# A change to a kernel

A Trainium2 kernel in Tile. Each change is traced through the code before it is run; then its result is given, and at the end why.

## The inputs

From the reference program:

~~~python
D_MODEL = 1024
BATCH = 1
SEQ = 512
DEPTH = 1
CTX_LEN = 256
GRID_W = 64
N_HEADS = 16
N_KV_HEADS = 4
GROUP = N_HEADS // N_KV_HEADS
HEAD_DIM = D_MODEL // N_HEADS
ATTN_WIDTH = N_HEADS * HEAD_DIM
KV_WIDTH = N_KV_HEADS * HEAD_DIM
WINDOW = 128
Q_BLOCK = 128
ROPE_BASE = 10000.0
CONV_WIDTH = D_MODEL
CONV_SIZE = 3
N_EXPERTS = 16
EXPERT_FF = D_MODEL
CAPACITY_FACTOR = 2
N_MOD = 6
IN_WIDTH = ATTN_WIDTH + 2 * KV_WIDTH + 3 * CONV_WIDTH + 2 * D_MODEL
EPS = 1e-6
NEG_INF = -1e30
CHUNK = 64
EXPAND = 2
E_A = EXPAND * D_MODEL // 2
E_B = EXPAND * D_MODEL // 2
A_GROUPS = 8
A_BLOCK = 128
B_GROUPS = 8
CONV_WIDTH_2 = 31
PLE_DIM = 256
NORM_EPS = 1e-6
LN_EPS = 1e-5
N_IN = 3 * E_A + 3 * E_B + 2 * D_MODEL
SPLIT_IDX = [E_A, 2 * E_A, 3 * E_A, 3 * E_A + E_B, 3 * E_A + 2 * E_B,
             3 * E_A + 3 * E_B, 3 * E_A + 3 * E_B + D_MODEL]
_drawn_inputs = setup_inputs
def setup_inputs(seed=0):
    out = dict(first_inputs(seed))
    for name, value in second_inputs(seed + 1).items():
        if name != "x":
            out[name + "_2"] = value
    return out
def setup_inputs(seed=0):
    import zlib
    import numpy as np
    out = dict(_drawn_inputs(seed))
    spreads = {}
    factors = {'ctx': 4.488,
     'b_mod': 2.902,
     'norm1_g': 6.328,
     'attn_sink': 8.0,
     'norm2_g': 28.949,
     'final_norm_g': 2.942,
     'b_in_2': 5.691,
     'a_ln_g_2': 22.746,
     'a_ln_b_2': 56.334,
     'a_bs_2': 8.874,
     'b_conv_b_2': 8.0,
     'b_gn_g_2': 16.178,
     'b_gn_b_2': 43.548,
     'ple_norm_g_2': 38.319,
     'c_ctx': 2.89}
    for name, (base, spread) in spreads.items():
        noise = np.random.default_rng([zlib.crc32(name.encode()), seed]).standard_normal(out[name].shape)
        drawn = base * np.exp(spread * noise) if base else spread * noise
        out[name] = jnp.asarray(drawn.astype(out[name].dtype))
    for name, factor in factors.items():
        out[name] = (out[name] * factor).astype(out[name].dtype)
    return out
~~~

## The kernel

This version passes the check below. Parts that the changes do not touch are left out, as marked.

~~~python
from contextlib import ExitStack
import numpy as np
import concourse.bass as bass
import concourse.tile as tile
from concourse import mybir
from concourse._compat import with_exitstack
F32 = mybir.dt.float32
F32R = mybir.dt.float32r
BF16 = mybir.dt.bfloat16
AF = mybir.ActivationFunctionType
OP = mybir.AluOpType
PSUM = bass.MemoryType.PSUM
T, D, L, HD, NE, CAP = 512, 1024, 256, 64, 16, 64
KT = D // 128
NT = T // 128
NEG = -1e30
# ... lines 17 to 25 left out
def _constants():
# ... lines 27 to 42 left out
    nxt = np.where(k <= q, 0.0, NEG).astype(np.float32)
    z = np.zeros((128, 128), np.float32)
    z2 = np.zeros((128, 256), np.float32)
    c[:, CL["mask"]] = np.concatenate([z2, prev, z, nxt, z2], 1)
# ... lines 47 to 50 left out
def tile_two_blocks(ctx: ExitStack, tc: tile.TileContext, a, out):
    nc = tc.nc
    ACT, DVE, PE, POOL, SP = nc.scalar, nc.vector, nc.tensor, nc.gpsimd, nc.sync
    ctx.enter_context(tc.manual_schedule())
    cp = ctx.enter_context(tc.tile_pool(name="cp", bufs=1))
# ... lines 56 to 77 left out
    def bank(name="pb", shape=(512,), dt=F32):
        return cur["ps"].tile([128] + list(shape), dt, name=name, tag="b")
# ... lines 80 to 90 left out
    xb = [big(f"x{i}", [2, D]) for i in range(2)]
    cb = big("ctx", [2, D])
    SP.dma_start(out=xb[0], in_=x_d[:, 0:2])
    for i, n in enumerate(("c", "c_ctx")):
# ... lines 95 to 103 left out
    for gi, g in enumerate(groups):
# ... lines 105 to 111 left out
    cw_rows, _ = rows("b_conv_w_2")
# ... lines 113 to 115 left out
    for d_, v in loads[:2]:
        ACT.dma_start(out=d_, in_=v)
# ... lines 118 to 132 left out
    def brows(tag, name, off=0, n=D, q=None):
        t_ = gp.tile([128, n], F32, name=tag + name, tag=tag)
# ... lines 135 to 141 left out
    def power(dst):
        POOL.tensor_tensor(dst, dst, mhalf.to_broadcast(list(dst.shape)), op=OP.pow)
# ... lines 144 to 149 left out
        p_ = bank()
        for i in range(n):
            PE.matmul(p_, zer[:, 0:128], zer, start=(i == 0), stop=(i == n - 1))
    def halves(w, *kind):
        return [(w[512 * h:512 * h + 512], 512 * n) + (kind if n and h else ()) for n in range(2) for h in range(2)]
    class Weights:
        def __init__(self, specs, allocs=None):
            self.allocs = {} if allocs is None else allocs
            self.specs, self.raw, self.parts = specs, {}, {}
            self.nd = self.ns = 0
        def load(self, upto):
            while self.nd <= min(upto, len(self.specs) - 1):
                w, c0 = self.specs[self.nd][:2]
# ... lines 163 to 168 left out
        def begin(self):
            while True:
# ... lines 171 to 173 left out
                kind = (self.specs[i] + (None,))[2]
# ... lines 175 to 187 left out
        def steps(self, i, n=4, lo_engine=None):
            if i < self.ns or i >= len(self.specs):
                return []
            st = []
            def step(j, second):
                if not st:
                    st.extend(self.begin())
                raw, hi, lo = st
                k = raw.shape[1] // n
                ks = slice(k * j, k * j + k)
                if second:
                    (lo_engine or DVE).tensor_tensor(lo[:, ks], raw[:, ks], hi[:, ks].bitcast(F32), op=OP.subtract)
                else:
                    ACT.activation(hi[:, ks], raw[:, ks], AF.Copy)
            return [lambda j=j: step(j // 2, j % 2) for j in range(2 * n)]
        def split(self, upto):
            while self.ns <= min(upto, len(self.specs) - 1):
                for f in self.steps(self.ns):
                    f()
        def get(self, i):
            if i not in self.parts and self.specs[i][2:] == ("raw",):
# ... lines 209 to 229 left out
        PE.matmul(ps, ah, bh, start=first, stop=False)
        PE.matmul(ps, ah, bl, start=False, stop=False)
        PE.matmul(ps, al, bh, start=False, stop=last)
    def gemm_ct(ps, w, m, xs, nk=KT):
        wh, wl = w
        ms = slice(m * 128, m * 128 + 128)
        for k in range(nk):
            mm3(ps, wh[:, k, ms], wl[:, k, ms], xs.hi(k), xs.lo(k), k == 0, k == nk - 1)
            yield
    def gemm_tc(ps, w, t, xs, nk=KT):
        wh, wl = w
        ts = slice(t * 128, t * 128 + 128)
        for k in range(nk):
            mm3(ps, xs.hi(k, ts), xs.lo(k, ts), wh[:, k], wl[:, k], k == 0, k == nk - 1)
            if k % 2:
                yield
    def run(gen):
        for _ in gen:
            pass
    RATE = 1.8
    class Filler:
# ... lines 251 to 254 left out
        def defer(self, steps, fn):
            self.late.append([steps, fn])
# ... lines 257 to 271 left out
        def share(self, rate):
            self.acc += rate
# ... lines 274 to 281 left out
        def run(self, gen):
            for _ in gen:
                self.tick()
    F = Filler()
    p_ = bank()
# ... lines 287 to 293 left out
        p_ = bank()
# ... lines 295 to 297 left out
        p_ = bank("pb", (256,))
# ... lines 299 to 305 left out
    def mod_cols(n, mr):
        p_ = bank("pb", (256,))
# ... lines 308 to 310 left out
        DVE.tensor_add(modc[:, c:c + 2, :], p_[:, 0:4].rearrange("p (a b) -> p a b", b=2),
                       column("b_mod", c, 2)[:, :, None].to_broadcast([128, 2, 2]))
# ... lines 313 to 318 left out
    def unit(t0, between=lambda: None):
# ... lines 320 to 322 left out
        rstd(rs[:, t0:t0 + 2], ss[:, t0:t0 + 2], D, 1e-6)
# ... lines 324 to 329 left out
    specs = [(w_in, 1024), (w_in, 1280), (w_in, 0)]
    mods = [(w_mod[512 * h:512 * h + 512], c, "raw") for c in (3072, 3584, 4096, 4608, 2048, 2560, 5120, 5632)
            for h in range(2)]
    for g in range(4):
        if g < 3:
            specs.append((w_in, 256 * (g + 1)))
        for c in (1536, 3584, 2560):
            specs.append((w_in, c + 256 * g))
            if len(mods) > 8:
                specs.append(mods.pop(0))
    for j in range(4):
        for p_ in ((w_in, 4608 + 256 * j), (w_pa1, 256 * j), (w_in, 5632 + 256 * j), (w_pc1, 256 * j)):
            specs.append(p_)
            if j in (1, 2):
                specs.append(mods.pop(0))
    specs += [(w_o1[512 * h:512 * h + 512], 512 * n) for h in range(2) for n in range(2)]
    W = Weights(specs)
    ci = [0]
    def nextw():
        i = ci[0]
        ci[0] += 1
        return i, W.get(i)
    W.load(0)
# ... lines 353 to 355 left out
    W.load(1)
# ... lines 357 to 361 left out
        p_ = bank()
# ... lines 363 to 369 left out
        p_ = bank("pb", (2, 256))
# ... lines 371 to 378 left out
    def gain1(k0):
        ks = slice(k0, k0 + 2)
        DVE.tensor_scalar(ga1[:, ks], modc[:, 8 + k0:10 + k0, :], 1.0, None, op0=OP.add)
        DVE.tensor_mul(ga1[:, ks], ga1[:, ks], column("norm1_g", k0, 2)[:, :, None].to_broadcast([128, 2, 2]))
# ... lines 383 to 389 left out
        DVE.tensor_scalar(l, t_, sc, sh, op0=OP.mult, op1=OP.add)
# ... lines 391 to 393 left out
        for p_ in banks:
# ... lines 395 to 424 left out
    st = W.steps(0)
    st.pop(0)()
    st.pop(0)()
# ... lines 428 to 433 left out
    wk = W.parts[0]
    kacc = [bank("ka") for _ in range(2)] + [kvc[:, 0:512]]
# ... lines 436 to 439 left out
    for f in st:
# ... lines 441 to 453 left out
    st1 = W.steps(1)
    unit(4, lambda: [st1.pop(0)() for _ in range(4)])
    for d_, v in loads[2:]:
        POOL.dma_start(out=d_, in_=v)
    wv = W.parts[1]
    vacc = [bank("va") for _ in range(2)] + [kvc[:, 512:1024]]
# ... lines 460 to 486 left out
    nextw(), nextw()
# ... lines 488 to 490 left out
    def rope(ps, t0):
        r = sp.tile([128, 2, 4, 64], F32, name="rope", tag="rope", bufs=1)
        s = sp.tile([128, 2, 4, 64], F32, name="ropes", tag="ropes", bufs=1)
        pv = ps.rearrange("p t (h d) -> p t h d", d=64)
        cs = C("cos").rearrange("p (t d) -> p t d", d=64)[:, t0:t0 + 2, None, :].to_broadcast([128, 2, 4, 64])
        DVE.tensor_mul(r, pv, cs)
# ... lines 497 to 499 left out
        for j in range(2):
            for h in range(2):
                DVE.tensor_mul(s5[:, j, :, h], p5[:, j, :, h, ::-1, :],
                               sn[:, t0 + j, None, h].to_broadcast([128, 4, 2, 16]))
# ... lines 504 to 507 left out
    def k_post(part):
# ... lines 509 to 511 left out
        k8 = kr.rearrange("p t h d -> p (t h) d")[:, :, None, :].to_broadcast([128, 8, 2, 64])
# ... lines 513 to 530 left out
    W.split(2)
# ... lines 532 to 536 left out
    W.load(3)
    sink8 = cp.tile([128, 16], F32, name="sink8")
    DVE.tensor_scalar(sink8, sink, 8.0, None, op0=OP.mult)
# ... lines 540 to 544 left out
    def ahead(nxt, step):
        if nxt and step >= lead[0]:
            nxt.pop(0)()
    def q_group(g):
        i, w = nextw()
        nxt = W.steps(i + 1)
# ... lines 551 to 562 left out
        for tp in range(2):
            pq = bank("pq", (2, 256))
            for j in range(2):
                for s, _ in enumerate(gemm_tc(pq[:, j], w, 2 * tp + j, hx)):
                    ahead(nxt, 8 * tp + 4 * j + s)
                    yield
# ... lines 569 to 573 left out
    def ct_chunk(xs, post, hooks=None):
        i, w = nextw()
        nxt = W.steps(i + 1)
        hooks = hooks or {}
        for m in range(2):
            p_ = bank()
            for s, _ in enumerate(gemm_ct(p_, w, m, xs)):
                ahead(nxt, 8 * m + s)
                for h in hooks.get(8 * m + s, ()):
                    h()
                yield
            post(m, p_)
    WIDE = [(t, h) for h in range(2) for t in range(NT)]
    DEEP = [(0, 0), (1, 0), (0, 1), (1, 1), (2, 0), (2, 1), (3, 0), (3, 1)]
    def tc512(xs, post, order, hooks=None, cut=False, split=True):
        ws, ps = {}, {}
        hooks = hooks or {}
        nxt = []
        for u, (t, h) in enumerate(order):
            if h not in ws:
                i, ws[h] = nextw()
                assert not nxt
                nxt = W.steps(i + 1) if split or not h else []
            pieces = 2 if cut and t == NT - 1 else 1
            if t not in ps:
                ps[t] = [bank() for c in range(pieces)]
            ts = slice(t * 128, t * 128 + 128)
            for c in range(pieces):
                cs = slice(c * 256, c * 256 + 256) if pieces > 1 else slice(0, 512)
                p_ = ps[t][c][:, 0:cs.stop - cs.start]
                for kk in range(4):
                    k = 4 * h + kk
                    mm3(p_, xs.hi(k, ts), xs.lo(k, ts), ws[h][0][:, kk, cs], ws[h][1][:, kk, cs], k == 0,
                        k == KT - 1)
                    if not c:
                        if nxt and (order is WIDE or u > 0 or kk):
                            r = 2 if order is DEEP and 1 not in ws else 1
                            for f in nxt[:r]:
                                f()
                            nxt = nxt[r:]
                        for f in hooks.get(4 * u + kk, ()):
                            f()
                if h:
                    post(t, cs, p_)
    def mod_hooks(h, dst, add, after):
        w = []
        def step(k):
            if not w:
                w.append(nextw()[1])
# ... lines 623 to 632 left out
    for i, (n, o) in enumerate((("b_mod", 3072), ("b_mod", 4096), ("norm2_g", 0))):
        v_ = bass.AP(tensor=a[n].tensor, offset=a[n].offset + o, ap=[[2, 128], [256, 4], [1, 2]])
        POOL.dma_start(out=bmp[:, 8 * i:8 * i + 8].rearrange("p (q k) -> p q k", k=2), in_=v_)
    def mod_columns(c, acc_):
        p_ = bank("pb", (4,))
        for j in range(4):
            cs = slice(256 * (j // 2) + j % 2, 256 * (j // 2) + 256, 2)
            PE.matmul(p_[:, j:j + 1], acc_[:, cs], onec, start=True, stop=True)
# ... lines 641 to 663 left out
    class Block:
# ... lines 665 to 706 left out
        def values(self):
# ... lines 708 to 710 left out
            for kk in range(nk + 1):
# ... lines 712 to 718 left out
                yield
# ... lines 720 to 726 left out
    def order():
        n = 0
        for g in range(4):
            if g < 3:
                yield q_group(g + 1)
            for post in conv_posts(g):
# ... lines 733 to 737 left out
                yield ct_chunk(hx, post, hooks)
# ... lines 739 to 748 left out
    for n, new in enumerate(blocks):
# ... lines 750 to 761 left out
        for _ in vals:
# ... lines 763 to 768 left out
    gp = ctx.enter_context(tc.tile_pool(name="gp", bufs=1, reuse_waits="tile"))
# ... lines 770 to 773 left out
    cur["ps"] = pb.enter_context(tc.tile_pool(name="psB", bufs=8, space=PSUM, reuse_waits="tile"))
# ... lines 775 to 778 left out
    one = gp.tile([128, 128], F32, name="one")
    DVE.memset(one, 1.0)
    def gate_start(tag, off):
        g_ = gp.tile([128, D], F32, name=tag, tag=tag)
        DVE.memset(g_, 0.0)
        ACT.dma_start(out=g_[0:1], in_=bass.AP(tensor=a["b_mod"].tensor, offset=a["b_mod"].offset + off,
                                               ap=[[0, 1], [1, D]]))
        return g_
    def gate_row(dst):
        p_ = bank()
        PE.matmul(p_, one, dst, start=True, stop=True)
# ... lines 790 to 800 left out
    elist = [(wmats[w][e][256 * q:256 * q + 256], 2, D) for p in range(8) for w in range(3)[:2 if p == 7 else 3]
# ... lines 802 to 807 left out
    def eload(tags):
        for tag in tags.split():
            i = len(etiles)
            if i < len(elist) and not (tag == "wr" and i >= len(elist) - 14):
                w, k, nc_ = elist[i]
                if tag == "X":
                    t_ = [gp.tile([128, D], F32, name="ewa", tag="g1b"),
                          cp.tile([128, CL["cmask"].start - nc0], F32, name="ewb", tag="cst2")[:, 0:D]]
# ... lines 816 to 825 left out
    for j in range(4):
# ... lines 827 to 837 left out
        for q, (xs, post) in enumerate(((hx, gate), (os_, proj_a), (hx, gate), (ys_, proj_c))):
# ... lines 839 to 849 left out
    xr = [big(f"xr{i}", [2, D]) for i in range(2)]
    W.load(len(specs) - 2)
# ... lines 852 to 855 left out
    def half(n):
        return slice(n * 512, n * 512 + 512)
# ... lines 858 to 864 left out
    def router_prep():
        p_ = bank("pb", (16,))
        for k in range(KT):
            PE.matmul(p_, sh2[:, k:k + 1].to_broadcast([128, 128]), wr_[:, k], start=(k == 0), stop=(k == KT - 1))
        DVE.tensor_scalar(rb, p_, -1.0, None, op0=OP.mult)
        DVE.scalar_tensor_tensor(wr_, wr_, -1.0, ga2[:, :, None].to_broadcast([128, KT, 16]), op0=OP.mult, op1=OP.mult)
    aff = gp.tile([128, NT, 32], F32, name="aff")
    DVE.memset(aff, 0.0)
    DVE.tensor_copy(aff[:, :, 16], C("tok"))
    x1_d = dp.tile([T, D], F32, name="x1_d")
# ... lines 875 to 877 left out
    lg = gp.tile([128, NT, 16], F32, name="lg")
# ... lines 879 to 882 left out
    tri_ = cp.tile([128, 512], BF16, name="tri_", tag="sT")
    tri, ones = tri_[:, 0:128], tri_[:, 128:256]
    ge = tri_[:, 256:384].rearrange("p (t c) -> p t c", t=NT)
    DVE.tensor_scalar(tri, C("mask")[:, 256:384], 0.0, None, op0=OP.is_equal)
# ... lines 887 to 889 left out
    def post_x1(t, s_, pv):
        DVE.tensor_mul(pv, pv, g1b[:, s_])
        DVE.tensor_add(xrow(t, s_), pv, xrow(t, s_))
    xTs = {}
    def half_T(t, n):
        p_ = bank("pT", (4, 128))
# ... lines 896 to 899 left out
        for sq in (late, not late):
            if sq:
                ACT.activation(tops, xrow(t, half(n)), AF.Square, accum_out=sq1[:, t, n:n + 1])
            else:
                ACT.activation(xTs[t], p_, AF.Copy)
    def rms(t):
        DVE.tensor_add(s1(t), sq1[:, t, 0:1], sq1[:, t, 1:2])
        rstd(s1(t), s1(t), D, 1e-6)
# ... lines 908 to 921 left out
        DVE.scalar_tensor_tensor(l, l, s1(t), rb, op0=OP.mult, op1=OP.add)
# ... lines 923 to 929 left out
    pw_d = dp.tile([128, NT, D], F32, name="pw_d")
    pw = {}
    def pw_load():
        pw["p"] = big("pk", [2, NT * 256])
        pw["w"] = big("wpl", [2, D])
# ... lines 935 to 943 left out
    def pw_tile(i):
        t, n = i // 2, i % 2
        p_ = bank("pw")
        for k in range(2):
            PE.matmul(p_, pw["p"][:, 1, k * 512 + t * 128:k * 512 + t * 128 + 128], pw["w"][:, k, half(n)],
                      start=(k == 0), stop=(k == 1))
            yield
        if t == 3:
            o = tops if n else affT
            ACT.activation(o, p_, AF.Copy)
            POOL.dma_start(out=pw_d[:, t, half(n)], in_=o)
        else:
            o = pw["p"][:, 0] if t == 2 else xe[:, t].rearrange("p k c -> p (k c)")
            ACT.activation(o[:, half(n)], p_, AF.Copy)
            if n:
                POOL.dma_start(out=pw_d[:, t], in_=o)
        yield
    sums = {}
    def out_quarter(u, n, h, hooks):
        i, w = nextw()
        nxt = W.steps(i + 1) if u < 3 else []
        for t in range(NT):
# ... lines 966 to 968 left out
            for kk in range(4):
                k = 4 * h + kk
                mm3(sums[n, t], mg.hi(k, ts), mg.lo(k, ts), w[0][:, kk], w[1][:, kk], k == 0, k == KT - 1)
                for f in nxt[:2]:
                    f()
                nxt = nxt[2:]
                for f in hooks.get(16 * u + 4 * t + kk, ()):
                    f()
            if h:
                post_x1(t, half(n), sums[n, t])
# ... lines 979 to 1018 left out
        DVE.max(out=m8, in_=a0)
# ... lines 1020 to 1040 left out
    PE.transpose(rt[:, 0, 0:16], thr.to_broadcast([16, 128]), ident[:16, :16])
    th = rt[:, 0, None, 0:16].to_broadcast([128, NT, 16])
# ... lines 1043 to 1045 left out
    PE.matmul(cnt, tri, ge, start=True, stop=False)
    for t in range(NT - 1):
        PE.matmul(cnt[:, t + 1:], ones, ge[:, t, None, :].to_broadcast([128, NT - 1 - t, 32]), start=False, stop=False)
    for t in range(NT):
        PE.matmul(cnt[:, :, 16:32], ones, ge[:, t, None, 0:16].to_broadcast([128, NT, 16]), start=False,
                  stop=(t == NT - 1))
    DVE.tensor_tensor(pp, ge, cnt, op=OP.mult)
    post = gp.tile([128, NT, 32], F32, name="post", tag="post")
# ... lines 1054 to 1058 left out
    def onehot(p):
        Gu[p] = tmp("Gu", (NT, 128))
        DVE.tensor_tensor(Gu[p].rearrange("p t (e s) -> p t e s", e=2),
                          C("iota")[:, None, None, :].to_broadcast([128, NT, 2, 64]),
                          post[:, :, 2 * p:2 * p + 2, None].to_broadcast([128, NT, 2, 64]), op=OP.is_equal)
    onehot(0)
    Gs = tmp("Gs", (NT, 128))
    DVE.tensor_mul(Gs, Gu[0], aff[:, :, 17:18].to_broadcast([128, NT, 128]))
# ... lines 1067 to 1076 left out
    def gates(p):
        p_ = bank("pg", (18,))
        for t in range(NT):
            PE.matmul(p_, Gu[p][:, t], aff[:, t, 0:18], start=(t == 0), stop=(t == NT - 1))
        if p:
            DVE.tensor_copy(ix[:, p:p + 1], p_[:, 16:17])
            DVE.tensor_copy(sl[:, p:p + 1], p_[:, 17:18])
        for e in range(2):
            es = slice(64 * e, 64 * e + 64)
            DVE.tensor_copy(gt_[es, p:p + 1], p_[es, 2 * p + e:2 * p + e + 1])
        if p:
            r = xe[:, p % 2].rearrange("p k c -> p (k c)")
            POOL.indirect_dma_start(out=r, out_offset=None, in_=x1_d,
                                    in_offset=bass.IndirectOffsetOnAxis(ap=ix[:, p:p + 1], axis=0))
            ACT.activation(r, r, AF.Copy, scale=sl[:, p:p + 1])
    def slots(p, n):
        r = xe[:, p % 2].rearrange("p k c -> p (k c)")
        p_ = bank("pg", (4, 128))
        for i in range(4):
            PE.transpose(p_[:, i], r[:, dcol(4 * n + i)], ident)
        for i in range(4):
            k = 4 * n + i
            DVE.tensor_scalar(xe[:, p % 2, k], p_[:, i], ga2[:, k:k + 1], sh2[:, k:k + 1], op0=OP.mult, op1=OP.add)
    GT = []
    def slots_T(p):
        if not p:
            GT.append(big2("GT", [4, 512], F32R))
        p_ = bank("pg", (512,))
        for t in range(NT):
            PE.transpose(p_[:, t * 128:t * 128 + 128], Gu[p][:, t], ident)
        ACT.activation(GT[0][:, p % 4], p_, AF.Copy)
    def pair_gemm(ps, i0, lhs, side=()):
        for q in range(4):
            for f in side[q:q + 1]:
                f()
            tiles = [etiles[i0 + 2 * q + e][0] for e in range(2)]
            for kk in range(2):
                k = 2 * q + kk
                for n in range(2):
                    for e in range(2):
                        PE.matmul(ps[64 * e:64 * e + 64, n], lhs(k, e), tiles[e][kk][:, n * 512:n * 512 + 512],
                                  start=(k == 0), stop=(k == KT - 1), tile_position=(0, 64 * e))
            for i in range(i0 + 2 * q, i0 + 2 * q + 2):
                if i not in (5, 9, 19):
                    eload(etiles[i][1])
    ybuf = {}
    def combine_half(p, t, n):
        p_ = bank("pg")
        lhs = GT[0][:, p % 4, t * 128:t * 128 + 128]
        if p == 7 and n:
            PE.matmul(p_, lhs.bitcast(F32), ylast, start=True, stop=True)
        else:
            PE.matmul(p_, lhs, ybuf[p][:, 0, n * 512:n * 512 + 512], start=True, stop=False)
            PE.matmul(p_, lhs, ybuf[p][:, 1, n * 512:n * 512 + 512], start=False, stop=True)
        DVE.tensor_add(xrow(t, half(n)), p_, xrow(t, half(n)))
    def combine(p, ts):
        for t in ts:
            for n in range(2):
                combine_half(p, t, n)
    def put_y(p, py, ns=(0, 1)):
        yt = {}
        for n in ns:
            yt[n] = tmp("yt")
            DVE.scalar_tensor_tensor(yt[n], py[n] if type(py) is list else py[:, n], gt_[:, p:p + 1], g2b[:, half(n)], op0=OP.mult, op1=OP.mult)
            ACT.activation(ybuf[p][:, 0, half(n)], yt[n], AF.Copy)
        for n in ns:
            DVE.tensor_sub(ybuf[p][:, 1, half(n)], yt[n], ybuf[p][:, 0, half(n)].bitcast(F32))
    ae = cp.tile([128, NT, 2], F32, name="ae")
    sq4 = cp.tile([128, NT, 2, 2], F32, name="sq4")
    xf = []
    def xrow2(t, s=slice(None)):
        return xf[t // 2][:, t % 2, s]
    def x2_half(t, n, tile_):
        combine_half(7, t, n)
        DVE.tensor_mul(xrow2(t, half(n)), xrow(t, half(n)), fng[:, half(n)])
        for i, row in enumerate((xrow, xrow2)):
            ACT.activation(tile_("sqx"), row(t, half(n)), AF.Square, scale=D ** -0.5,
                           accum_out=sq4[:, t, n, i:i + 1])
    w2 = a["w_in_2"][0]
    U0, V0, ZA0, AB0, AG0, ZB0, GA0, GB0 = (i * D for i in range(8))
# ... lines 1157 to 1163 stand in the diff
        specs += [(w2, GA0 + 256 * j), (a["w_pa_2"][0], 256 * j)]
    specs += [(w2, GB0 + 256 * j) for j in range(4)]
    specs += [(w2, ZB0 + 256 * j) for j in range(4)]
    specs += [(a["w_pb_2"][0], 256 * j) for j in range(4)]
    specs += halves(a["w_out_2"][0], "mx") + halves(a["w_ple_gate_2"][0])
    W = Weights(specs, {"mx": lambda sh: (big3("wxh", sh, F32R), big("wxl", sh, F32R))})
    ci[0] = 0
    lead[0] = 1
    cmat = identr
    rsel = None
    for p in range(8):
        i0 = 24 * p
        def xlhs(k, e):
            return xe[:, p % 2, k, 64 * e:64 * e + 64]
        pa_ = bank3("pa_")
        side = []
        if p == 0:
            side = [lambda k=k: gather(*k) for k in ((0, 1, 2), (3, 4), (5, 6), (7,))]
        else:
            side = [lambda: None] + [lambda t=t: combine(p - 1, t) for t in ((0,), (1,), (2, 3))]
        pair_gemm(pa_, i0, xlhs, side)
        hb = big("hb", [2, D])
        for n in range(2):
            ACT.activation(hb[:, 0, n * 512:n * 512 + 512], pa_[:, n], AF.Silu)
        pu = bank3("pu")
        side = [lambda: gates(p + 1) if p < 7 else None, lambda: gates(0) if not p else None]
        pair_gemm(pu, i0 + 8, xlhs, side)
        for n in range(2):
            DVE.tensor_mul(hb[:, 0, n * 512:n * 512 + 512], pu[:, n], hb[:, 0, n * 512:n * 512 + 512])
        slots_T(p)
        for n in range(2):
            p_ = bank("pg", (4, 128))
            for i in range(4):
                PE.transpose(p_[:, i], hb[:, 0, dcol(4 * n + i)], ident)
            d_ = hb[:, 1, n * 512:n * 512 + 512].rearrange("p (a b) -> p a b", b=128)
            if n:
                DVE.tensor_copy(d_, p_)
            else:
                ACT.activation(d_, p_, AF.Copy)
        if p < 6:
            onehot(p + 2)
        side = []
        if p < 7:
            slots(p + 1, 0)
            side = [lambda: None, lambda: slots(p + 1, 1)]
        if p == 5:
            fng = gp.tile([128, D], F32, name="fng", tag="g1b")
            cst3 = cp.tile([128, CL["cmask"].start - nc0], F32, name="cst3", tag="cst2")
            ACT.dma_start(out=fng, in_=brow("final_norm_g", 0, D))
        py = bank3("py")
        def hlhs(k, e):
            return hb[:, 1, k * 128 + 64 * e:k * 128 + 64 * e + 64]
        if p < 7:
            pair_gemm(py, i0 + 16, hlhs, side)
            ybuf[p] = big("yb", [2, D], F32R)
            put_y(p, py)
            continue
        i0 += 16
        W.load(1)
        py = [py[:, 0], bank3("py1")[:, 0]]
        xf.extend(big(f"xf{i}", [2, D]) for i in range(2))
        strip = gp.tile([128, 128], F32R, name="strip", tag="post")
        rsel = strip[0:64, 96:104]
        DVE.tensor_scalar(strip, ident, 0.0, None, op0=OP.mult)
        for z in range(2):
            DVE.tensor_scalar(strip[:, 31 + 32 * z:32 + 32 * z], ident[:, 0:1], 0.0, 1.0 / 128, op0=OP.mult, op1=OP.add)
        DVE.tensor_add(rsel, ident[0:64, 0:8], ident[0:64, 32:40])
        DVE.tensor_scalar(cmat, ident, -1.0 / 128, None, op0=OP.add)
        ybuf[p] = big("yb", [2, D], F32R)
        for n in range(2):
            for q, (k0, nk) in enumerate(lasts[n]):
                if n and q == 2:
                    for t in range(2):
                        x2_half(t, 0, tmp)
                if n and q == 3:
                    for t in range(2, NT):
                        x2_half(t, 0, tmp)
                tiles = [etiles[i0 + e][0] for e in range(2)]
                i0 += 2
                for k in range(k0, k0 + nk):
                    for e in range(2):
                        PE.matmul(py[n][64 * e:64 * e + 64], hlhs(k, e), tiles[e][k - k0], start=(k == 0),
                                  stop=(k == KT - 1), tile_position=(0, 64 * e))
            if n:
                ylast = hb[:, 0, half(1)]
                DVE.scalar_tensor_tensor(ylast, py[1], gt_[:, p:p + 1], g2b[:, half(1)], op0=OP.mult, op1=OP.mult)
            else:
                put_y(p, py, [n])
    pc.close()
    pq2.close()
    cv = ctx.enter_context(tc.tile_pool(name="cv", bufs=9, reuse_waits="tile"))
    bp3 = ctx.enter_context(tc.tile_pool(name="bp3", bufs=4, reuse_waits="tile"))
    tq = ctx.enter_context(tc.tile_pool(name="tq", bufs=3, reuse_waits="tile"))
    cur["ps"] = ctx.enter_context(tc.tile_pool(name="psD", bufs=8, space=PSUM, reuse_waits="tile"))
    def big3(name, shape, dt=F32):
        return bp3.tile([128] + shape, dt, name=name, tag="B3")
# ... lines 1260 to 1282 stand in the diff
        DVE.scalar_tensor_tensor(ae[:, t, 0:1], sq4[:, t, 0, 0:1], 1e-6, sq4[:, t, 1, 0:1], op0=OP.add, op1=OP.add)
        DVE.tensor_add(ae[:, t, 1:2], sq4[:, t, 0, 1:2], sq4[:, t, 1, 1:2])
        DVE.scalar_tensor_tensor(ae[:, t, 1:2], ae[:, t, 0:1], 1e-6, ae[:, t, 1:2], op0=OP.mult, op1=OP.add)
        power(ae[:, t])
    def x2_diag(t):
        DVE.tensor_scalar(dg[:, t], ident, ae[:, t, 1:2], None, op0=OP.mult)
    def xf_row(t):
        ACT.activation(xrow2(t), xrow2(t), AF.Copy, scale=ae[:, t, 0:1])
    w0 = W.steps(0)
    def w0_do(n):
        for _ in range(n):
            w0.pop(0)()
    hT = {}
    def h2_T(t, k):
        if not t:
            hT[k] = bank("hT", (NT, 128))
        PE.matmul(hT[k][:, t], xrow2(t, slice(k * 128, k * 128 + 128)), dg[:, t], start=True, stop=True)
    def h2_put(k):
        p_ = hT.pop(k).rearrange("p a b -> p (a b)")
        g_ = column("norm_g_2", k)
        ACT.activation(h2.hi(k), p_, AF.Copy, scale=g_)
        DVE.scalar_tensor_tensor(h2.lo(k), p_, g_, h2.hi(k).bitcast(F32), op0=OP.mult, op1=OP.subtract)
    K0 = 6
    for t in range(NT):
        x2_half(t, 1, lambda name: jk)
        if t:
# ... lines 1309 to 1314 stand in the diff
            h2_T(t, k)
    x2_stats(NT - 1)
    x2_diag(NT - 2)
    for k in range(K0):
        h2_T(NT - 2, k)
    w0_do(2)
    x2_diag(NT - 1)
    for k in range(K0):
        h2_T(NT - 1, k)
        h2_put(k)
        if k in (1, 3):
            w0_do(2)
    def first_chunk(post):
        i, (wh, wl) = 0, W.parts[0]
        ci[0] = 1
        ps = [bank() for m in range(2)]
        nxt = W.steps(1)
        for k in range(KT):
            if k == 6:
                W.parts.pop(0)
            for z, (w_, x_) in enumerate(((wh, h2.hi), (wl, h2.hi), (wh, h2.lo))):
                for m in range(2):
                    PE.matmul(ps[m], w_[:, k, m * 128:m * 128 + 128], x_(k), start=(k == 0 and z == 0),
                              stop=(k == KT - 1 and z == 2))
            if k in (1, 2):
                for t in range(NT):
                    h2_T(t, k + 5)
                h2_put(k + 5)
            if k == 3:
                w0_do(2)
            if k > 3:
                for f in nxt[:2]:
                    f()
                nxt = nxt[2:]
        for m in range(2):
            post(m, ps[m])
    wsb = big3("wsb", [2, 8, 128])
    wsT = big3("wsT", [2, 8, 128])
    cmk = cst3[:, D + 192:D + 320]
    def spatial_load():
        POOL.dma_start(out=wsb[:, 0], in_=a["a_ws_2"][0].rearrange("g i j -> i g j"))
        POOL.dma_start(out=wsb[:, 1].rearrange("p a b -> p (a b)"), in_=brow("a_bs_2", 0, D))
        POOL.dma_start(out=cmk, in_=a["consts"][:, CL["cmask"]])
        POOL.dma_start(out=bvb, in_=brow("b_in_2", V0, D))
    def spatial_mask():
        DVE.tensor_mul(wsb[:, 0], wsb[:, 0], cmk[:, None, :].to_broadcast([128, 8, 128]))
    def spatial_T(n):
        p_ = bank("pT", (4, 128))
        for g in range(4):
            PE.transpose(p_[:, g], wsb[:, 0, 4 * n + g], ident)
        ACT.activation(wsT[:, 0, 4 * n:4 * n + 4], p_, AF.Copy)
    def spatial_bias(n):
        p2 = bank("pT", (4, 128))
        PE.matmul(p2, one, wsT[:, 0, 4 * n:4 * n + 4], start=True, stop=True)
        for g in range(4):
            DVE.scalar_tensor_tensor(wsT[:, 1, 4 * n + g], p2[:, g], column("a_ln_b_2", 4 * n + g),
                                     wsb[:, 1, 4 * n + g], op0=OP.mult, op1=OP.add)
    bhooks = {0: ({}, {}), 1: ({}, {1: [spatial_mask], 6: [lambda: spatial_T(0)], 9: [lambda: spatial_T(1)],
                                    11: [lambda: spatial_bias(0)], 14: [lambda: spatial_bias(1)]}),
              2: ({}, {4 * t: [lambda t=t: xf_row(t)] for t in range(NT)}), 3: ({}, {})}
    BG = []
    def bg(n):
        while n > 0 and BG:
            for f in BG.pop(0):
                if f:
# ... lines 1380 to 1391 stand in the diff
        ACT.activation(gsp[:, 0], src, AF.Copy)
        POOL.tensor_tensor(gsp[:, 1], src, gsp[:, 0].bitcast(F32), op=OP.subtract)
    def conv_tap(ct, k):
        def f():
            if k == 0:
                co[ct] = cv.tile([128, 512], F32, name="co", tag="cv")
                DVE.tensor_scalar(co[ct], cin[ct][:, 0:512], ctap(0, ct), column("b_conv_b_2", ct), op0=OP.mult,
                                  op1=OP.add)
            else:
                DVE.scalar_tensor_tensor(co[ct], cin[ct][:, k:k + 512], ctap(k, ct), co[ct], op0=OP.mult, op1=OP.add)
        return f
    def gn_center(ct):
        p_ = bank()
        for z in range(2):
            PE.matmul(p_, cmat, gsp[:, z], start=(z == 0), stop=(z == 1))
        sq = tm("sq")
        ACT.activation(sq, p_, AF.Square)
        ACT.activation(co[ct], p_, AF.Copy)
        sqs[ct] = sq
    sqs = {}
    def gn_var(ct):
        for z in range(2):
            PE.matmul(pvar[:64], strip[:, 31 - ct:95 - ct], gsp[:, z], start=(ct == 0 and z == 0),
                      stop=(ct == 7 and z == 1))
    def gn_steps(ct):
        return [lambda: gn_split(co[ct]), lambda: gn_center(ct), lambda: gn_split(sqs.pop(ct)), lambda: gn_var(ct)]
    def conv_bg(ct):
        gn = dict(zip((2, 7, 11, 16), gn_steps(ct - 1))) if ct else {}
        for k in range(31):
            BG.append([conv_tap(ct, k), gn.get(k)])
    for j in range(4):
        sg = {}
        def post_g(m, p_):
            sg[m] = tm("sg")
            ACT.activation(sg[m], p_, AF.Sigmoid, bias=column("b_in_2", (AG0 // 128) + 2 * j + m))
        def post_ab(m, p_):
            ct = 2 * j + m
            cin[ct] = cv.tile([128, 542], F32, name="cin", tag="cv")
            DVE.memset(cin[ct][:, 0:30], 0.0)
            DVE.scalar_tensor_tensor(cin[ct][:, 30:542], p_, column("b_in_2", (AB0 // 128) + ct), sg[m], op0=OP.add,
                                     op1=OP.mult)
            conv_bg(ct)
        if j:
            run_bg(ct_chunk(h2, post_g, bhooks[j][0]), 0.55)
        else:
            spatial_load()
# ... lines 1438 to 1445 stand in the diff
            DVE.bn_aggr(mv[:, t], st[:, t].rearrange("p a b -> p (a b)"))
        rstd(vr[:, 0], mv[:, :, 1], 1, 1e-5)
    def v_shift():
        DVE.scalar_tensor_tensor(vr[:, 1], mv[:, :, 0], -1.0, vr[:, 0], op0=OP.mult, op1=OP.mult)
    def v_norm(t):
        r = v[t // 2][:, t % 2]
        ACT.activation(r, r, AF.Identity, bias=vr[:, 1, t:t + 1], scale=vr[:, 0, t:t + 1])
    vhooks = {0: [v_stats], 3: [v_shift]}
    for t in range(NT):
        vhooks[5 + 3 * t] = [lambda t=t: v_norm(t)]
    def mix(names):
        n = [0]
        def f(name, shape, dt=F32):
            n[0] += 1
            return (big3 if names[n[0] - 1] else big)(name, shape, dt)
        return f
    ya = Split("ya", 512, mix((1, 1, 0, 0)))
    ug = big3("ug", [4, 512])
    for j in range(4):
        def post_u(m, p_):
            ct = 2 * j + m
            ACT.activation(ug[:, ct % 4], p_, AF.Gelu_apprx_tanh, bias=column("b_in_2", ct))
        def mixed(m):
            ct = 2 * j + m
            u_ = ug[:, ct % 4]
            pm = bank("pm", (4, 128))
            for n in range(4):
                PE.matmul(pm[:, n], v[n // 2][:, n % 2, ct * 128:ct * 128 + 128], wsT[:, 0, ct], start=True, stop=True)
            t_ = tm()
            tv = t_.rearrange("p (n i) -> p n i", n=4)
            DVE.scalar_tensor_tensor(tv, pm, column("a_ln_g_2", ct),
                                     wsT[:, 1, ct][:, None, :].to_broadcast([128, 4, 128]), op0=OP.mult, op1=OP.add)
            DVE.tensor_mul(u_, u_, t_)
        def post_z(m, p_):
            ct = 2 * j + m
            t_ = tm()
            ACT.activation(t_, p_, AF.Silu, bias=column("b_in_2", (ZA0 // 128) + ct))
            DVE.tensor_mul(t_, t_, ug[:, ct % 4])
            ya.put(ct, t_)
        run_bg(ct_chunk(h2, post_u, {} if j else vhooks), 0.5)
        run_bg(ct_chunk(h2, post_z, {3: [lambda: mixed(0)], 6: [lambda: mixed(1)]}), 0.5)
    ma = [big(f"ma{i}", [4, 512]) for i in range(2)]
    for j in range(4):
        def post_ga(m, p_):
            ct = 2 * j + m
            ACT.activation(ma[ct // 4][:, ct % 4], p_, AF.Sigmoid, bias=column("b_in_2", (GA0 // 128) + ct))
        def post_pa(m, p_):
            ct = 2 * j + m
            DVE.tensor_mul(ma[ct // 4][:, ct % 4], p_, ma[ct // 4][:, ct % 4])
        run_bg(ct_chunk(h2, post_ga), 0.65)
        run_bg(ct_chunk(ya, post_pa), 0.65)
    gb = [big3(f"gb{i}", [4, 512]) for i in range(2)]
    for j in range(4):
        def post_gb(m, p_):
            ct = 2 * j + m
            ACT.activation(gb[ct // 4][:, ct % 4], p_, AF.Sigmoid, bias=column("b_in_2", (GB0 // 128) + ct))
        if j < 3:
            run_bg(ct_chunk(h2, post_gb), 0.75)
    bg(10000)
    def gn_rstd():
        rv = tm("rv")[0:64]
        DVE.tensor_scalar(rv, pvar[:64], 1e-5, None, op0=OP.add)
        ACT.activation(rv, rv, AF.Sqrt)
        DVE.reciprocal(rv, rv)
        ACT.activation(rvs, rv, AF.Copy)
        DVE.tensor_sub(rvs[32:64], rv[32:64], rvs[32:64].bitcast(F32))
    rvs = cv.tile([64, 512], F32R, name="rvs", tag="cv")
    gl = gn_steps(7)
    run(ct_chunk(h2, post_gb, {1: [gl[0]], 4: [gl[1]], 6: [gl[2]], 10: [gl[3]], 13: [gn_rstd]}))
    yb = Split("yb", 512, mix((1, 1, 0, 0)))
    for j in range(4):
        def hn(m):
            ct = 2 * j + m
            pr = bank("pr")
            PE.matmul(pr, rsel[:, ct:ct + 1].to_broadcast([64, 128]), rvs, start=True, stop=True)
            DVE.tensor_mul(co[ct], pr, co[ct])
            ACT.activation(co[ct], co[ct], AF.Silu, bias=column("b_gn_b_2", ct), scale=column("b_gn_g_2", ct))
        def post_zb(m, p_):
            ct = 2 * j + m
            t_ = tm()
            ACT.activation(t_, p_, AF.Silu, bias=column("b_in_2", (ZB0 // 128) + ct))
            DVE.tensor_mul(t_, t_, co[ct])
            yb.put(ct, t_)
        hooks = {3: [lambda: hn(0)], 6: [lambda: hn(1)]}
        run(ct_chunk(h2, post_zb, hooks))
# ... lines 1531 to 1547 left out
    def norm3(t):
# ... lines 1549 to 1551 left out
        x3r[t] = [cv.tile([128, 512], F32, name="x3r", tag="cv") for _ in range(2)]
        for n in range(2):
            DVE.scalar_tensor_tensor(x3r[t][n], xrow2(t, half(n)), r, plg[:, half(n)], op0=OP.mult, op1=OP.mult)
# ... lines 1555 to 1562 left out
    def post_x3(n, t, cs, p_):
        DVE.tensor_add(xrow2(t, half(n)), p_, xrow2(t, half(n)))
        ACT.activation(tm("jk"), xrow2(t, half(n)), AF.Square, scale=D ** -0.5, accum_out=sq2[:, t, n:n + 1])
    tc512(m2, lambda *x: post_x3(0, *x), WIDE)
    x4 = Split("x4", 512, mix((1, 1, 0, 0)))
    tc512(m2, lambda *x: post_x3(1, *x), DEEP,
          {14: [lambda: norm3(0)], 18: [lambda: norm3(1)], 20: [lambda: put_x3(0)], 26: [lambda: norm3(2)],
           28: [lambda: put_x3(1)]})
    pwt = [big(f"pw{i}", [2, D]) for i in range(2)]
# ... lines 1572 to 1574 left out
    def gate_x4(cs, p_):
        t_ = tm()[:, 0:cs.stop - cs.start]
        ACT.activation(t_, p_, AF.Sigmoid)
        return t_
    def add_x4(t, cs, t_):
        DVE.tensor_mul(t_, pwt[t // 2][:, t % 2, cs], t_)
        DVE.tensor_add(xrow2(t, cs), t_, xrow2(t, cs))
    def square_x4(t, cs, i):
        ACT.activation(tm("jk")[:, 0:cs.stop - cs.start], xrow2(t, cs), AF.Square, scale=D ** -0.5,
                       accum_out=sq3[:, t, i:i + 1])
    def finish(t):
# ... lines 1586 to 1590 left out
        DVE.scalar_tensor_tensor(xrow2(t, half(1)), xrow2(t, half(1)), r, fgb[:, half(1)], op0=OP.mult, op1=OP.mult)
        SP.dma_start(out=out_d[:, t, half(1)], in_=xrow2(t, half(1)))
        ACT.activation(xrow2(t, half(0)), xrow2(t, half(0)), AF.Copy, scale=r)
        SP.dma_start(out=out_d[:, t, half(0)], in_=xrow2(t, half(0)))
    def post_x4a(t, cs, p_):
        t_ = gate_x4(cs, p_)
        add_x4(t, cs, t_)
        square_x4(t, cs, 0)
        DVE.tensor_mul(xrow2(t, cs), xrow2(t, cs), fgb[:, cs])
    def post_x4b(t, cs, p_):
        cs = slice(512 + cs.start, 512 + cs.stop)
        t_ = gate_x4(cs, p_)
        if t < NT - 1:
            add_x4(t, cs, t_)
            square_x4(t, cs, 1)
            if t < NT - 2:
                finish(t)
        elif cs.stop < D:
            finish(t - 1)
            add_x4(t, cs, t_)
        else:
            square_x4(t, slice(512, 768), 1)
            add_x4(t, cs, t_)
            square_x4(t, cs, 2)
            finish(t)
    tc512(x4, post_x4a, WIDE, {3: [lambda: put_x3(2)], 7: [lambda: put_x3(3)]})
    tc512(x4, post_x4b, DEEP, None, True, False)
# ... lines 1618 to 1622 left out
def kernel(**inputs):
# ... lines 1624 to 1630 left out
    out = nc.dram_tensor("out", (1, T, D), F32, kind="ExternalOutput").ap()
# ... lines 1632 to 1635 left out
~~~

## The check

Each version is built for the chip and then run in the instruction-level simulator with its race detector on. The run must end, and the outputs must be finite and agree with the reference within bounds. A version can fail by a data race, a semaphore race, a deadlock, NaN or inf, wrong values, a read of memory that it has not written, or a refusal by the build. The simulator fills memory that was never written with NaN and refuses most reads of bytes that still belong to an earlier tile. Tile gives a tile its slot at its first write; tiles of one tag take their slots in the order in which the code first writes them, while other ready work may be reordered; a deadlock over slots is found when the kernel is built. The race detector takes semaphore waits and drains, with what follows from them, as order. Queue order serves between TensorE's matmuls and transposes, except in the row-tile case below; on another engine it does not order a compute instruction's write after an earlier compute instruction's read, whatever the distance. It also counts as data races, when nothing orders them, two engines on one PSUM bank and 32-partition quadrant, reads included; two matmuls from different row tiles of one tiling mode into one bank and quadrant; and two Pool instructions in which different Q7 cores both read or both write the same 16 partitions, the cores being counted from each operand's start partition. A wait on an engine's compute instruction covers its earlier compute instructions. Most reads of SBUF or PSUM bytes last written under another tensor's name are refused, padding included.

## Change 1, to the kernel above

~~~diff
--- before.py
+++ after.py
@@ -1157,7 +1157,7 @@
     specs = []
     for j in range(4):
         specs += [(w2, AG0 + 256 * j), (w2, AB0 + 256 * j)]
-    specs += [(w2, V0 + 256 * j) for j in range(4)]
+    specs += halves(w2[:, V0:V0 + D])
     for j in range(4):
         specs += [(w2, U0 + 256 * j), (w2, ZA0 + 256 * j)]
     for j in range(4):
@@ -1260,23 +1260,14 @@
     def tm(name="t", shape=(512,)):
         return tq.tile([128] + list(shape), F32, name=name, tag="t")
     bvb = cst3[:, 0:D]
-    st = gp.tile([128, NT, 4, 6], F32, name="st")
+    st = gp.tile([128, NT, 2, 6], F32, name="st")
     mv = cp.tile([128, NT, 2], F32, name="mv")
     v = [big(f"v{i}", [2, D]) for i in range(2)]
-    def v_chunk(j):
-        i, w = nextw()
-        nxt = W.steps(i + 1)
-        for tp_ in range(2):
-            p_ = bank("pv", (2, 256))
-            for jj in range(2):
-                for s, _ in enumerate(gemm_tc(p_[:, jj], w, 2 * tp_ + jj, h2)):
-                    ahead(nxt, 8 * tp_ + 4 * jj + s)
-                    yield
-            d_ = v[tp_][:, :, 256 * j:256 * j + 256]
-            DVE.tensor_add(d_, p_, bvb[:, 256 * j:256 * j + 256][:, None, :].to_broadcast([128, 2, 256]))
-            ACT.activation(d_, d_, AF.Gelu_apprx_tanh)
-            for jj in range(2):
-                DVE.bn_stats(st[:, 2 * tp_ + jj, j], v[tp_][:, jj, 256 * j:256 * j + 256])
+    def post_v(n, t, cs, p_):
+        d_ = v[t // 2][:, t % 2, half(n)]
+        DVE.tensor_add(d_, p_, bvb[:, half(n)])
+        ACT.activation(d_, d_, AF.Gelu_apprx_tanh)
+        DVE.bn_stats(st[:, t, n], d_)
     dg = cv.tile([128, NT, 128], F32, name="dg", tag="cv")
     jk = cv.tile([128, 512], F32, name="jk", tag="cv")
     def x2_stats(t):
@@ -1309,6 +1300,9 @@
             x2_stats(t - 1)
         if t > 1:
             x2_diag(t - 2)
+    p_ = bank()
+    for i in range(10):
+        PE.matmul(p_, tri, tri_, start=(i == 0), stop=(i == 9))
     h2 = Split("h2", 512)
     for t in range(2):
         for k in range(K0):
@@ -1380,12 +1374,14 @@
                     f()
             n -= 1
     bgf = [0.0]
+    def some_bg(rate):
+        bgf[0] += rate
+        k = int(bgf[0])
+        bgf[0] -= k
+        bg(k)
     def run_bg(gen, rate):
         for _ in gen:
-            bgf[0] += rate
-            k = int(bgf[0])
-            bgf[0] -= k
-            bg(k)
+            some_bg(rate)
     cin, co = {}, {}
     gsp = gp.tile([128, 2, 512], F32R, name="gsp", tag="g2b")
     def gn_split(src):
@@ -1438,8 +1434,8 @@
             first_chunk(post_g)
             pvar = bank("pvar", (512,))
         run_bg(ct_chunk(h2, post_ab, bhooks[j][1]), 0.55)
-    for j in range(4):
-        run_bg(v_chunk(j), 0.5)
+    for n in range(2):
+        tc512(h2, lambda *x: post_v(n, *x), WIDE, {s: [lambda: some_bg(0.5)] for s in range(32)})
     vr = cp.tile([128, 2, NT], F32, name="vr")
     def v_stats():
         for t in range(NT):
~~~

### Trace

1. Hunks in order.
   - Specs: four 1024-row V specs become `halves(w2[:, V0:V0 + D])`, which is four specs of 512 rows by 512 columns.
   - `st` goes from [128, NT, 4, 6] to [128, NT, 2, 6]. `v_chunk` is removed and `post_v` is added, touching `v`, `bvb`, `st` and PSUM tag "b".
   - After the x2 loop, one `bank()` and ten `PE.matmul(p_, tri, tri_, ...)` are added.
   - `run_bg` is split so that `some_bg` holds its body.
   - The V loop becomes two `tc512(h2, ..., WIDE, hooks)` calls with hook keys 0 to 31.

2. Spec order against consumption. `halves` iterates n outside and h inside, giving (h0,n0), (h1,n0), (h0,n1), (h1,n1).
   - `WIDE` is `[(t, h) for h in range(2) for t in range(NT)]`. So u=0 takes h=0 by `nextw()`, and u=4 takes h=1.
   - For n=0 these are rows 0:512 and 512:1024 at columns V0+0:512. For n=1 they are the same rows at V0+512. No `kind` is given, so the third element is None.
   - The spec count stays at four, so every later index is unchanged.
   - `k = 4 * h + kk` pairs `xs.hi(k, ts)` with `ws[h][0][:, kk, cs]`, which is row block 4h+kk of the weight. The contraction is complete and correct.
   - The body of `load` is left out. A column-sliced view plus c0 keeps its offset and row pitch in any ordinary slicing, and the printed lines show nothing against it.

3. Split-ahead steps. Does `assert not nxt` hold?
   - At u=0, `W.steps(i + 1)` returns 8 closures. `order is WIDE` allows one pop per kk with r=1, so they are gone after u=0 and u=1. At u=4 the list is empty.
   - At u=4 steps for the next spec are taken and gone by u=5. For n=1, h=1 the next spec is U0, split here before `ct_chunk(h2, post_u)` takes it.
   - The first half is split by the AB chunk of j=3, through its own `W.steps(i + 1)`. In `step`, `raw.shape[1] // n` is 4 // 4 = 1, so slices 0:1 to 3:4 cover the tile.
   - A raw part is 4·512 elements, as before with 8·256. In WIDE order h0's parts have their last read at u=3, so their slot can serve the next split.

4. PSUM in `tc512`. Four banks `ps[0..3]` are open from u=0..3 until `post` at u=4..7.
   - `pvar` keeps one of the 8. A hook may run `gn_center`, which takes one transient bank and frees it after its two ACT reads. That makes 6 at most for one n.
   - For n=1 the four new banks are first written after n=0's last. With three other slots and n=0 banks freed by `DVE.tensor_add(d_, p_, ...)`, no bank waits on a later instruction.
   - Each accumulation has its own bank: start at k=0 (h=0, kk=0) and stop at k=7. Another group's `first_mm` falls in another bank, so by the Trainium skill's PSUM page it clears nothing here.

5. `post_v` operands. `p_` is [128, 512], `bvb[:, half(n)]` is [128, 512] and `d_` is `v[t // 2][:, t % 2, half(n)]`, also [128, 512].
   - The DVE add has one PSUM input and one SBUF input, which is legal. `bvb` is written by `spatial_load`, called at j=0 before this loop.
   - The lambda reads `n` within the same iteration, so late binding does no harm.
   - `bn_stats` writes `st[:, t, n]` for t 0..3 and n 0..1, which is all 8 groups. `bn_aggr` over `(a b)` = 12 values merges two groups of 512 instead of four of 256. Mean and variance over 1024 are the same. The Trainium skill does not state a length limit for this instruction.

6. Background rate. The old loop had 4 yields per t, 4 t per chunk and 4 chunks: 64 ticks at 0.5. The new one has keys 4u+kk = 0..31, twice: 64 ticks at 0.5. `BG` therefore drains 32 entries as before. `some_bg` carries `bgf[0]` unchanged. No removed line carried a wait.

7. The added matmuls. Stationary `tri` is `tri_[:, 0:128]`, and moving is all of `tri_`, [128, 512] bf16. Output `p_` is [128, 512] fp32, exactly one bank, with start at i=0 and stop at i=9. Size and dtype are legal. `p_` is never read, so its values do not matter, and the bank is free after the tenth matmul. Are all 512 columns written?

8. The writers of `tri_`, made by `cp.tile([128, 512], BF16, name="tri_", tag="sT")`.
   - Columns 0:128 are written by `DVE.tensor_scalar(tri, C("mask")[:, 256:384], ...)`.
   - Columns 128:256 are `ones`, whose fill is not printed but must exist, since `PE.matmul(cnt[:, t + 1:], ones, ...)` reads it.
   - Columns 256:384 are `ge`, NT·32 = 128 columns, read by `PE.matmul(cnt, tri, ge, ...)` and by `tensor_tensor(pp, ge, cnt)`, so it is filled before.
   - Columns 384:512 have no view and no printed writer. `tri`, `ones` and `ge` end at 384.
   - Every earlier printed use reads one of these three views, so the passing code never needed the last 128 columns.

9. Could an unseen line fill them? Lines 887 to 889, after the `tri` write, are left out and are not guessed at. On the printed lines, the moving operand reads 256 bytes per partition (columns 384:512) that no instruction wrote under the name `tri_`. The tag "sT" suggests the slot may have carried an earlier tile, so the bytes are either that tile's data or the NaN fill. Either way the check refuses the read, even though the product is discarded.

10. Place in the run. The ten matmuls come after the x2 loop and before `h2 = Split("h2", 512)`, thus before any `tc512` of V. No printed later tile takes the tag "sT", so `tri_` itself should still hold its slot. The remaining bank count is small: one here beside the transient `combine_half` bank, then six `hT` banks, within 8. No deadlock follows.

11. Weighing. The V restructuring closes on order, indices, banks and statistics. The one open place is the moving operand `tri_`, 128 columns wider than its three views. That read happens on every schedule and comes first in the run. The forecast is a refused read of unwritten or foreign bytes. The doubt that remains is a fill of the whole tile in the left-out lines.

Verdict before the run: it reads memory that it has not written, or goes out of bounds (chance of passing: 27 in 100).

### Result

The version read memory that it had not written, or went out of bounds.

~~~text
RuntimeError: Attempt to read data for sbuf tensor tri__5069 (id: 458) accessed memory that's potentially conflicting with
  - sT_105 (line 288, id: 21)
~~~

## Trying a fix

Steps 8 and 9 found this fault. The refused tensor `tri__5069` is `tri_`, read whole by `PE.matmul(p_, tri, tri_, ...)`; `sT_105` is the earlier tile of tag "sT" whose bytes remain in columns 384:512. Repeating the written view `tri` four times keeps 512 moving columns without those bytes.

~~~diff
--- before.py
+++ after.py
@@ -1301,7 +1301,7 @@
         if t > 1:
             x2_diag(t - 2)
-    p_ = bank()
+    p_ = bank("pb", (4, 128))
     for i in range(10):
-        PE.matmul(p_, tri, tri_, start=(i == 0), stop=(i == 9))
+        PE.matmul(p_, tri, tri[:, None, :].to_broadcast([128, 4, 128]), start=(i == 0), stop=(i == 9))
     h2 = Split("h2", 512)
     for t in range(2):
~~~

Both operands now lie in columns 0:128, which the printed `DVE.tensor_scalar(tri, ...)` writes. The output shape (4, 128) matches the broadcast and still fills one bank of 512 fp32 values, so no space is added. A middle broadcast already serves as moving operand in the `cnt` matmuls. The risk left is in the V path, which runs only now: the left-out `load` with a column-sliced weight, and slots of split weights. The count of five or six banks favours a pass. Chance of passing: 84 in 100.

The patched version passed the check.

The pass confirms that every byte the ten matmuls now read was written under `tri_`, and that the V path, with its split weights and banks, holds in the simulator; the patched version was not run on a chip. The patch cures the fault. It adds no wait and keeps ten matmuls of 512 moving columns, giving up only the varied data of a discarded product. Filling columns 384:512 before the matmuls would be another place to mend.

## Why change 1 failed

The deciding rule is the checker's: most reads of bytes last written under another tensor's name are refused, padding included, and a matmul's read of its moving operand is one of them, whatever becomes of the result.

The kernel before the change had the 512-column tile too, but its printed uses go through the three views `tri`, `ones` and `ge`, so the tail was not read.

No printed line reads this `p_`, and the next accumulation group in the bank begins with `start`. Stale SBUF bytes there would therefore change no output on a chip: only the checker objects. That is read from the code, not run.

The trace in hindsight. Step 8 decided it: `Columns 384:512 have no view and no printed writer`. Step 9's 256 bytes recount correctly as 128 columns of 2 bytes, and the message settles its two alternatives as an earlier tile's data. The doubt in step 11 about a fill of the whole tile in the left-out lines is settled too: none covered all of the tail.

Steps 2 and 8 rested in part on left-out lines, the body of `load` and the fill of `ones`, and said so. The patched version passed with the V path unchanged, which bears out step 2; it no longer reads `ones` in the added matmuls.

To carry over. When an added instruction reads a whole tile that earlier code used only through views, add up the columns those views cover and look for a writer of the rest, above all where the tile's tag had an earlier tenant.
